# Hybrid convolution and state-space layers, differential attention, and a mixture of experts

A Trainium2 kernel in raw Bass, and a series of changes to it. Each change is traced through the code, then its result is given.

The trunk streams 159 weight units through four slots: SyncE loads a unit, ScalarE makes its high part, GpSimd the low part, and TensorE multiplies the parts into PSUM. Token tiles are normalized, transposed on TensorE into banks 4 to 7, and split by ScalarE and VectorE into high and low parts before they serve as operands. The expert part scatters token rows into slots in DRAM and runs a loop of up to 14 passes, each handling up to 160 rows of one expert in eleven rounds of gate, up and down matmuls. Weights rotate through four slots, token rows for the next pass are loaded and transposed during the current one, and results are stored, gathered back and added to the residual. Hand-written semaphores with counted thresholds order all engines and DMAs.

## The inputs

The reference program's inputs, by name, type and shape:

~~~text
x: float32 [1, 512, 1024]
even_norm_mix: float32 [1, 1024]
even_w_in: float32 [1, 1024, 5392]
even_conv_w: float32 [1, 3, 1024]
ssd_conv_w: float32 [1, 4, 1280]
ssd_conv_b: float32 [1, 1280]
ssd_dt_bias: float32 [1, 16]
ssd_a_log: float32 [1, 16]
ssd_d: float32 [1, 16]
ssd_norm_g: float32 [1, 1024]
even_w_out: float32 [1, 2048, 1024]
even_norm_ffn: float32 [1, 1024]
ffn_w_gate: float32 [1, 1024, 2816]
ffn_w_up: float32 [1, 1024, 2816]
ffn_w_down: float32 [1, 2816, 1024]
odd_norm_mix: float32 [1, 1024]
attn_w_qkv: float32 [1, 1024, 3072]
attn_q_norm: float32 [1, 64]
attn_k_norm: float32 [1, 64]
attn_lambda_q1: float32 [1, 64]
attn_lambda_k1: float32 [1, 64]
attn_lambda_q2: float32 [1, 64]
attn_lambda_k2: float32 [1, 64]
attn_sub_norm: float32 [1, 128]
attn_w_o: float32 [1, 1024, 1024]
odd_norm_ffn: float32 [1, 1024]
moe_w_router: float32 [1, 1024, 8]
moe_w_gate: float32 [1, 8, 1024, 2816]
moe_w_up: float32 [1, 8, 1024, 2816]
moe_w_down: float32 [1, 8, 2816, 1024]
~~~

## The kernel

This version passes the check below. Parts that the changes do not touch are left out, as marked.

~~~python
import math
import numpy as np
import concourse.bass as bass
from concourse import mybir
F32 = mybir.dt.float32
F32R = mybir.dt.float32r
I32 = mybir.dt.int32
U32 = mybir.dt.uint32
ALU = mybir.AluOpType
ACT = mybir.ActivationFunctionType
AX = mybir.AxisListType
P = 128
D = 1024
SEQ = 512
NT = SEQ // P
KD = D // P
EPS = 1e-6
SSD_HEADS, SSD_HD, SSD_N = 16, 64, 64
GROUP_HEADS = SSD_HEADS // 2
XBC_TILES = (D + 4 * SSD_N) // P
COL_CG, COL_HV, COL_Z, COL_XBC = D, 2 * D, 3 * D, 4 * D
COL_END = 4 * D + XBC_TILES * P + SSD_HEADS
HEADS, HD = 16, 64
PAIRS = HEADS // 2
SCALE = 1.0 / math.sqrt(HD)
LAMBDA_INIT = 0.8 - 0.6 * math.exp(-0.3)
NEG = -1e30
FF = 2816
FT = FF // P
HALF_FT = FT // 2
HALF_UNITS = (HALF_FT + 1) // 2
E = 8
CAP = 160
MAXPASS = (2 * SEQ + E * (CAP - 1)) // CAP
ROUNDS = FT // 2
WSLOTS = 4
EARLY = WSLOTS - 1
WIDTHS = (112, 128, 136, 144, CAP)
RAW_SLOTS = 4
HL_SLOTS = 4
AHEAD = 3
UNIT = KD * P
U_XBC = 0
U_DT = U_XBC + XBC_TILES
U_Z = U_DT + 1
U_A = U_Z + 8
U_OUT = U_A + 3 * KD
U_FF = U_OUT + 16
FF_HALF = 2 * HALF_FT + 2 * HALF_UNITS
U_QKV = U_FF + 2 * FF_HALF
U_WO = U_QKV + 24
N_UNITS = U_WO + 8
G_Z, G_OUT, G_DOWN, G_QKV, G_WO = 0, 2, 4, 8, 14
R_CONV, R_SCONV, R_SBIAS = 0, 3 * KD, 3 * KD + 4 * XBC_TILES
N_ROWS = R_SBIAS + XBC_TILES
def build_trunk(nc, t, y_dram, h_slots):
    base = (nc.sbuf_base + 63) // 64 * 64
    top = nc.sbuf_usable_end
    def place(name, shape, dtype, offset):
        n = int(np.prod(shape[1:])) * 4
        assert base + offset + n <= top, (name, base + offset + n - top)
        return nc.alloc_sbuf_tensor_at(name, shape, dtype, offset=base + offset), offset + n
# ... lines 63 to 125 left out
    ps = nc.alloc_psum_tensor("ps", [P, 8, 512], F32)
    def flat(ap):
        return ap.bitcast(F32)
    sems = {}
    def sem(name):
        sems[name] = nc.alloc_semaphore(name)
        return sems[name]
# ... lines 133 to 164 left out
    def feature_unit(w, c):
        return w[:, c:c + P].rearrange("(k p) n -> p k n", p=P), (KD, P)
    def token_unit(w, k0, c, n=2):
        return w[k0 * P:(k0 + n) * P, c:c + 512].rearrange("(k p) n -> p k n", p=P), (n, 512)
# ... lines 169 to 184 left out
    def size(u):
        return units[u][1][0] * units[u][1][1]
# ... lines 187 to 203 left out
    def load_expert_round(sp, e, r):
        wg, wu, wd = w_slots[r % WSLOTS]
        c = slice(2 * P * r, 2 * P * (r + 1))
        for dst, src in ((wg, t["moe_w_gate"][0][e, :, c]), (wu, t["moe_w_up"][0][e, :, c]),
                         (wd, t["moe_w_down"][0][e, c, :])):
            sp.dma_start(dst[:], src.rearrange("(k p) n -> p k n", p=P)).then_inc(w_in[r % WSLOTS], 16)
    block = nc.Block()
    block.__enter__()
    @block.sync
    def _(sp):
        rows = [(t["even_conv_w"][0].rearrange("j (f p) -> (j f) p", p=P), R_CONV, 3 * KD),
                (t["ssd_conv_w"][0].rearrange("j (f p) -> (j f) p", p=P), R_SCONV, 4 * XBC_TILES),
                (t["ssd_conv_b"].rearrange("o (f p) -> (o f) p", p=P), R_SBIAS, XBC_TILES)]
        for tt in range(NT):
            sp.dma_start(x_sb[:, tt, :], t["x"][0, tt * P:(tt + 1) * P, :]).then_inc(x_in[tt], 16)
        sp.dma_start(gain[:], gains[0][0].partition_broadcast(P)).then_inc(gain_in, 16)
        for src, r, n in rows:
            sp.dma_start(rows_sb[r:r + n, :], src).then_inc(rows_in, 16)
        for i, name in enumerate(("ssd_dt_bias", "ssd_a_log", "ssd_d")):
            sp.dma_start(small[:, 16 * i:16 * i + 16], t[name][0].partition_broadcast(P)).then_inc(small_in, 16)
        def load(u):
            src, (k, n) = units[u]
            if u >= RAW_SLOTS:
                sp.wait_ge(lo_done, u - RAW_SLOTS + 1)
            sp.dma_start(raw[:, u % RAW_SLOTS, 0:k * n].rearrange("p (k n) -> p k n", k=k),
                         src).then_inc(unit_in[u % RAW_SLOTS], 16)
        def load_gain(k):
            sp.wait_ge(h_ready, NT * k)
            sp.dma_start(gain[:], gains[k][0].partition_broadcast(P)).then_inc(gain_in, 16)
        zero_blocks = [(rows, r) for r in range(0, y_dram.shape[0], P) for rows in (y_dram, h_slots)]
        for u in range(N_UNITS):
            load(u)
            if U_XBC + 5 <= u:
                if u == U_XBC + 5:
                    sp.wait_ge(zero_ready, 1)
                for rows, r in zero_blocks[2 * (u - U_XBC - 5):2 * (u - U_XBC - 4)]:
                    m = min(P, rows.shape[0] - r)
                    sp.dma_start(rows[r:r + m, :], mix[0:m, 0:D // P, :].rearrange("p a b -> p (a b)")
                                 ).then_inc(y_zeroed, 16)
            if u == U_A:
                load_gain(1)
            if u == U_OUT + 8:
                load_gain(2)
            if u == U_FF + 8:
                load_gain(3)
            if u == U_FF + 2 * FF_HALF - 6:
                sp.wait_ge(ff_lo_done, FT)
                sp.dma_start(trig[:], t["rope"].rearrange("(t p) a c -> p t a c", p=P)).then_inc(att_in, 16)
                for i, name in enumerate(("attn_q_norm", "attn_k_norm", "attn_lambda_q1", "attn_lambda_k1",
                                          "attn_lambda_q2", "attn_lambda_k2")):
                    sp.dma_start(att_small[:, HD * i:HD * i + HD],
                                 t[name][0].partition_broadcast(P)).then_inc(att_in, 16)
                sp.dma_start(small[:, 63:64], t["attn_sub_norm"].rearrange("o d -> d o")).then_inc(att_in, 16)
                sp.dma_start(w_router[:], t["moe_w_router"][0].rearrange("(k p) e -> p k e", p=P)).then_inc(moe_in, 16)
        load_gain(4)
        sp.wait_ge(turned, 40)
        for r in range(EARLY):
            load_expert_round(sp, 0, r)
    @block.tensor
    def _(pe):
        def begin_unit(u):
            pe.wait_ge(lo_done, u + 1)
        def feature_out(u, bank, xh, xl):
            begin_unit(u)
            s = u % HL_SLOTS
            for k in range(KD):
                wh, wl = w_hi[:, s, k * P:(k + 1) * P], w_lo[:, s, k * P:(k + 1) * P]
                pe.matmul(ps[:, bank, :], wh, xh[:, k, :], start=(k == 0), stop=False)
                pe.matmul(ps[:, bank, :], wh, xl[:, k, :], start=False, stop=False)
                last = pe.matmul(ps[:, bank, :], wl, xh[:, k, :], start=False, stop=(k == KD - 1))
            last.then_inc(unit_used, 1)
        def token_out(g, u0, depth, source, between=None):
            b0 = 4 * (g % 2)
            for i in range((depth + 1) // 2):
# ... lines 278 to 289 left out
                last.then_inc(unit_used, 1)
        def of(hi, lo, k0=0):
            return lambda k, tt: (hi[:, k - k0, tt * P:(tt + 1) * P], lo[:, k - k0, tt * P:(tt + 1) * P])
        def turn(n, tt, source):
            pe.wait_ge(h_ready, NT * n + tt + 1)
            for half in range(2):
                i = 8 * n + 2 * tt + half
                bank = 4 + (2 * tt + half) % 4
                if 2 * tt + half >= 4:
                    pe.wait_ge(lo_ev, i - 3)
                for j in range(4):
                    c = (4 * half + j) * P
                    mm = pe.transpose(ps[:, bank, j * P:(j + 1) * P], source(tt)[:, c:c + P], ident[:])
                mm.then_inc(turned, 1)
        def normed_tile(tt):
            return normed[tt % 2]
        def turned_parts(n, tt):
            pe.wait_ge(lo_ev, 8 * n + 2 * tt + 2)
        def first_features(n, u0):
            turn(n, 0, normed_tile)
            turn(n, 1, normed_tile)
            for half in range(2):
                turned_parts(n, 2 * half + 1)
                cut = slice(256 * half, 256 * half + 256)
                for i in range(4):
# ... lines 315 to 325 left out
                    elif i < 2:
                        turn(n, 2 + i, normed_tile)
        def first_tokens(n, u0, source, hi, lo):
            turn(n, 0, source)
            turn(n, 1, source)
# ... lines 331 to 348 left out
        pe.wait_ge(rows_in, 48)
        pe.transpose(ps[:, 5, 0:N_ROWS], rows_sb[0:N_ROWS, :], ident[0:N_ROWS, 0:N_ROWS]).then_inc(rows_turned, 1)
        first_features(0, U_XBC)
        for f in range(4, XBC_TILES):
# ... lines 353 to 363 left out
        def ssd_first(c):
# ... lines 365 to 372 left out
            for f in range(KD):
                pe.transpose(ps[:, 3 + f // 4, (f % 4) * P:(f % 4 + 1) * P], xbcT[:, f, ts], ident[:])
            pe.transpose(ps[:, 5, 0:P], xbcT[:, KD, ts], ident[:]).then_inc(xs_turned, 1)
            d = dts[:, 1, c * 16:c * 16 + 16]
            pe.matmul(ps[:, 5, 128:144], t_incl[:], d, start=True, stop=True)
# ... lines 378 to 387 left out
        def decay_sums(c, h):
            pe.wait_ge(dtri_ready, 4 * c + h + 1)
            if h >= 2:
                pe.wait_ge(seg_exp, 4 * c + h - 1)
            pe.matmul(ps[:, 6 + h % 2, :], t_gt[:], dtri[:, h % 2].rearrange("p a b -> p (a b)"),
                      start=True, stop=True).then_inc(seg_done, 1)
# ... lines 394 to 413 left out
        for a in range(KD):
# ... lines 415 to 429 left out
            (ssd_second if a % 2 else ssd_first)(a // 2)
        def turn_y(i, tile):
            if (i, tile) == (0, NT - 1):
                pe.wait_ge(y_evac, NT)
            if i in (1, 2) and tile in (1, 3):
                turn(1, 2 * i - 2 + tile // 2, lambda tt: zs[:, tt, :])
            if (i, tile) == (4, 0):
                turned_parts(1, NT - 1)
        pe.wait_ge(bg_used, KD)
        pe.wait_ge(ya_lo, KD)
        def mixed(k, tt):
            return of(act_b_hi, act_b_lo)(k, tt) if k < KD else of(act_a_hi, act_a_lo, KD)(k, tt)
# ... lines 442 to 480 left out
        N = len(items)
# ... lines 482 to 517 left out
    def _(act):
        made = [0]
        def high_parts(upto):
            while made[0] <= min(upto, N_UNITS - 1):
                u = made[0]
                act.wait_ge(unit_in[u % RAW_SLOTS], 16 * (u // RAW_SLOTS + 1))
                if u >= HL_SLOTS:
                    act.wait_ge(unit_used, u - HL_SLOTS + 1)
                act.activation(w_hi[:, u % HL_SLOTS, 0:size(u)], raw[:, u % RAW_SLOTS, 0:size(u)],
                               ACT.Copy).then_inc(hi_done, 1)
                made[0] += 1
        def after(u):
            high_parts(u + AHEAD)
            act.wait_ge(unit_used, u + 1)
        def root_mean_squares(k, tile_ready):
            for tt in range(NT):
                tile_ready(tt)
                act.drain()
                act.activation(squares, x_sb[:, tt, :], ACT.Square,
                               accum_out=stat[:, 8 * k + tt:8 * k + tt + 1])
                act.drain()
                act.activation(stat[:, 8 * k + 4 + tt:8 * k + 5 + tt], stat[:, 8 * k + tt:8 * k + tt + 1], ACT.Sqrt,
                               scale=1.0 / D, bias=stat[:, 60:61]).then_inc(rms_done, 1)
        def turned_high(n, hi, u0, scale=1.0):
            for tt in range(NT):
                if tt == 1:
                    high_parts(u0 + AHEAD)
                for half in range(2):
                    i = 8 * n + 2 * tt + half
                    act.wait_ge(turned, i + 1)
                    act.activation(hi[:, 4 * half:4 * half + 4, tt * P:(tt + 1) * P],
                                   ps[:, 4 + (2 * tt + half) % 4, :].rearrange("p (a b) -> p a b", a=4),
                                   ACT.Copy, scale=scale).then_inc(hi_ev, 1)
        def load_root_table():
            act.activation(stat[:, 62:63], stat[:, 60:61], ACT.Sqrt)
        squares = ps[:, 0:2, :].rearrange("p a b -> p (a b)")
        act.wait_ge(pads_ready, 1)
        load_root_table()
        root_mean_squares(0, lambda tt: act.wait_ge(x_in[tt], 16))
        high_parts(AHEAD - 1)
        turned_high(0, act_a_hi, 0)
        for f in range(XBC_TILES + 1):
            if f < XBC_TILES:
                after(U_XBC + f)
                if f >= 2:
                    act.wait_ge(xbc_conv, f - 1)
                act.activation(xbc_in[:, f % 2, 3:515], ps[:, f % 4, :], ACT.Copy).then_inc(xbc_evac, 1)
            if f >= 1:
                act.wait_ge(xbc_conv, f)
                act.activation(xbcT[:, f - 1, :], xbc_acc[:, (f - 1) % 2, :], ACT.Silu).then_inc(xbc_silu, 1)
        after(U_DT)
        act.activation(dt_rows[:], ps[:, 4, :], ACT.Copy).then_inc(dt_evac, 1)
        for g in range(2):
            high_parts(U_Z + 4 * g + AHEAD)
            if g == 0:
                high_parts(U_Z + 4)
            after(U_Z + 4 * g + 3)
            for tt in range(NT):
                act.activation(zs[:, tt, 512 * g:512 * g + 512], ps[:, 4 * g + tt, :], ACT.Silu).then_inc(z_evac, 1)
        act.wait_ge(dt_abs, 1)
        act.activation(dts[:, 3, :], dts[:, 2, :], ACT.Exp, scale=-1.0)
        act.activation(small[:, 48:64], small[:, 16:32], ACT.Exp).then_inc(dt_exp, 1)
        def ssd_first(c):
            act.wait_ge(xs_turned, c + 1)
# ... lines 582 to 586 left out
            act.wait_ge(ssd_small, c + 1)
            act.activation(b_tok[:], ps[:, 5, 0:P], ACT.Copy).then_inc(xs_evac, 1)
            if c >= 1:
                act.wait_ge(y_evac, c)
# ... lines 591 to 596 left out
        def decays(c, h):
            act.wait_ge(seg_done, 4 * c + h + 1)
            act.activation(mix[:, 4 * h:4 * h + 4, :], ps[:, 6 + h % 2, :].rearrange("p (a b) -> p a b", a=4),
                           ACT.Exp).then_inc(seg_exp, 1)
        def ssd_second(c):
            act.wait_ge(y_evac, c + 1)
            for g in range(2):
                act.activation(xw[:, 512 * g:512 * g + 512], zs[:, c, 512 * g:512 * g + 512], ACT.Square,
                               accum_out=stat[:, 40 + 2 * c + g:41 + 2 * c + g])
            act.drain().then_inc(y_sq, 1)
        for a in range(KD):
            after(U_A + 3 * a)
            if a >= 1:
                act.wait_ge(cghv_ready, a)
            act.activation(cg_sb, ps[:, 0, :], ACT.Copy).then_inc(cg_evac, 1)
            if a % 2:
                decays(a // 2, 2)
            high_parts(U_A + 3 * a + 2 + AHEAD)
            if a % 2:
                decays(a // 2, 3)
            act.wait_ge(unit_used, U_A + 3 * a + 3)
            act.wait_ge(bg_used, a + 1)
            act.activation(act_b_hi[:, a, :], conv_acc, ACT.Copy).then_inc(ya_hi, 1)
            (ssd_second if a % 2 else ssd_first)(a // 2)
        high_parts(U_OUT + AHEAD)
        act.drain()
        act.activation(stat[:, 48:56], stat[:, 40:48], ACT.Sqrt, scale=2.0 / D,
                       bias=stat[:, 60:61]).then_inc(y_rms, 1)
        high_parts(U_OUT + 1 + AHEAD)
        turned_high(1, act_a_hi, U_OUT)
        for g in range(2):
            for i in range(8):
                high_parts(U_OUT + 8 * g + i + AHEAD)
        load_root_table()
        act.wait_ge(unit_used, U_FF)
        root_mean_squares(1, lambda tt: act.wait_ge(acc_evac, 5 + tt))
        turned_high(2, act_a_hi, U_FF)
        for half in range(2):
            u0 = U_FF + half * FF_HALF
            for f in range(HALF_FT):
                n = half * HALF_FT + f
                after(u0 + 2 * f)
                if n >= 2:
                    act.wait_ge(ff_mul, n - 1)
                act.activation(ff_gate[:, n % 2, :], ps[:, 2 * (n % 2), :], ACT.Silu).then_inc(ff_silu, 1)
                high_parts(u0 + 2 * f + 1 + AHEAD)
                act.wait_ge(ff_mul, n + 1)
                if half and f == 0:
                    act.wait_ge(unit_used, u0)
                act.activation(ff_hi[:, f, :], ff_val[:, n % 2, :], ACT.Copy).then_inc(ff_hi_done, 1)
            for i in range(2 * HALF_UNITS):
                high_parts(u0 + 2 * HALF_FT + i + AHEAD)
        load_root_table()
        root_mean_squares(2, lambda tt: act.wait_ge(acc_evac, 21 + tt))
        turned_high(3, act_a_hi, U_QKV)
        act.wait_ge(lam_exp, 1)
        act.activation(head_ss[:, 34:36], head_ss[:, 32:34], ACT.Exp).then_inc(lam_exp, 1)
        for g in range(6):
            for i in range(4):
                high_parts(U_QKV + 4 * g + i + AHEAD)
            act.wait_ge(unit_used, U_QKV + 4 * g + 4)
            if g < 4:
                for tt in range(NT):
                    n = 4 * g + tt
                    if n >= 1:
                        act.wait_ge(qk_rms, n)
                    act.activation(sq_tmp[:], ps[:, 4 * (g % 2) + tt, :], ACT.Square).then_inc(qk_sq, 1)
                    act.wait_ge(qk_rms, n + 1)
                    act.activation(head_ss[:, 8:16], head_ss[:, 0:8], ACT.Sqrt, scale=1.0 / HD,
                                   bias=stat[:, 60:61]).then_inc(qk_root, 1)
            else:
                for tt in range(NT):
                    act.activation(v_tok[:, tt, 512 * (g - 4):512 * (g - 4) + 512], ps[:, 4 * (g % 2) + tt, :],
                                   ACT.Copy).then_inc(v_evac, 1)
        for n in range(16):
            act.wait_ge(qk_turned, n + 1)
            act.activation((qT, kT)[n // 8][:, n % 8, :], ps[:, n % 4, :], ACT.Copy).then_inc(qk_evac, 1)
        items = [(pair, i) for pair in range(PAIRS) for i in reversed(range(NT))]
        N = len(items)
        for n in range(N + 3):
# ... lines 677 to 686 left out
            if 2 <= n < N + 2:
# ... lines 688 to 690 left out
                if n >= 4:
                    act.wait_ge(heads_out, n - 3)
                act.activation(diffT[:, n % 2, 0:w], ps[:, 4 + n % 2, 0:w], ACT.Copy).then_inc(diffT_ready, 1)
            if n >= 3:
                pair, i = items[n - 3]
                act.wait_ge(heads_evac, n - 2)
                act.drain()
                act.activation(sq_tmp[:, 0:P], o_tok[:, i, pair * P:(pair + 1) * P], ACT.Square,
                               accum_out=head_ss[:, 8 * i + pair:8 * i + pair + 1])
        act.drain()
        act.activation(head_ss[:, 32:64], head_ss[:, 0:32], ACT.Sqrt, scale=1.0 / P,
                       bias=stat[:, 60:61]).then_inc(o_rms, 1)
        turned_high(4, act_b_hi, U_WO, small[:, 63:64])
        for i in range(8):
            high_parts(U_WO + i + AHEAD)
    @block.gpsimd
    def _(pool):
        made = [0]
        def low_parts(upto):
            while made[0] <= min(upto, N_UNITS - 1):
                u = made[0]
                pool.wait_ge(hi_done, u + 1)
                pool.tensor_tensor(w_lo[:, u % HL_SLOTS, 0:size(u)], raw[:, u % RAW_SLOTS, 0:size(u)],
                                   flat(w_hi[:, u % HL_SLOTS, 0:size(u)]), ALU.subtract).then_inc(lo_done, 1)
                made[0] += 1
        pool.memset(ones[:], 1.0)
        pool.memset(ident[:], 0.0)
        pool.drain()
        pool.affine_select(ident[:], ident[:], [[-1, P]], ALU.not_equal, 1.0, base=0, channel_multiplier=1)
        pool.affine_select(t_incl[:], ones[:], [[1, P]], ALU.is_ge, 0.0, base=0, channel_multiplier=-1)
        pool.affine_select(t_gt[:], ones[:], [[-1, P]], ALU.is_gt, 0.0, base=0, channel_multiplier=1)
# ... lines 722 to 724 left out
        low_parts(U_A + AHEAD - 1)
        def heads(ap, lo, n):
            return ap[:, lo:lo + n].unsqueeze(2).to_broadcast([P, n, SSD_HD])
        def ssd_first(c):
# ... lines 729 to 742 left out
        def log_decays(c, h):
            d = dts[:, 1, c * 16 + 4 * h:c * 16 + 4 * h + 4]
            if 4 * c + h >= 2:
                pool.wait_ge(seg_done, 4 * c + h - 1)
            pool.tensor_tensor(dtri[:, h % 2], t_incl[:].unsqueeze(1).to_broadcast([P, 4, P]),
                               d.unsqueeze(2).to_broadcast([P, 4, P]), ALU.mult).then_inc(dtri_ready, 1)
        def ssd_second(c):
            pool.wait_ge(ssd_out, c + 1)
            pool.tensor_tensor(xw[:].rearrange("p (h d) -> p h d", h=SSD_HEADS),
                               xs[:].rearrange("p (h d) -> p h d", h=SSD_HEADS),
                               heads(small, 32, 16), ALU.mult).then_inc(dx_ready, 1)
        pool.wait_ge(small_in, 48)
        pool.wait_ge(dt_ready, 1)
# ... lines 756 to 779 left out
    def _(dve):
        def norm(k):
# ... lines 782 to 794 left out
            turned_low(n, NT - 1, act_a_hi, act_a_lo)
        def turned_low(n, tt, hi, lo, scale=1.0):
            for half in range(2):
                dve.wait_ge(hi_ev, 8 * n + 2 * tt + half + 1)
                dve.scalar_tensor_tensor(lo[:, 4 * half:4 * half + 4, tt * P:(tt + 1) * P],
                                         ps[:, 4 + (2 * tt + half) % 4, :].rearrange("p (a b) -> p a b", a=4), scale,
                                         flat(hi[:, 4 * half:4 * half + 4, tt * P:(tt + 1) * P]),
                                         ALU.mult, ALU.subtract).then_inc(lo_ev, 1)
        def col(r):
            return cols[:, r:r + 1]
        def add_to_x(g, last_unit, c0):
            dve.wait_ge(unit_used, last_unit + 1)
            for tt in range(NT):
                xx = x_sb[:, tt, c0:c0 + 512]
                dve.tensor_tensor(xx, ps[:, 4 * (g % 2) + tt, :], xx, ALU.add).then_inc(acc_evac, 1)
# ... lines 810 to 816 left out
        for f in range(XBC_TILES):
# ... lines 818 to 823 left out
            for j in range(1, 4):
                dve.drain()
                ins = dve.scalar_tensor_tensor(acc, src[:, j:j + 512], w[j], acc, ALU.mult, ALU.add)
            ins.then_inc(xbc_conv, 1)
        T16 = NT * SSD_HEADS
        dve.wait_ge(dt_turned, 1)
# ... lines 830 to 860 left out
        def ssd_first(c):
            dve.wait_ge(es_ready, c + 1)
            for g in range(2):
                dve.tensor_tensor(cbm[:, g, :], ps[:, 5, 192 + P * g:192 + P * g + P], t_incl[:], ALU.mult)
            dve.drain()
            weigh(c, 0)
            weigh(c, 1)
        def weigh(c, h):
            dve.wait_ge(seg_exp, 4 * c + h + 1)
            m = mix[:, 4 * h:4 * h + 4, :]
            dve.tensor_tensor(m, m, cbm[:, h // 2, :].unsqueeze(1).to_broadcast([P, 4, P]),
                              ALU.mult).then_inc(mix_ready, 1)
        def ssd_second(c):
            def grouped(ap):
                return ap.rearrange("p (h d) -> p h d", h=GROUP_HEADS)
            def spread(rows, lo):
                return es[rows, lo:lo + 8].unsqueeze(2).to_broadcast([rows.stop - rows.start, 8, SSD_HD])
            every = slice(0, P)
# ... lines 879 to 924 left out
        for c in range(NT):
            for g in range(2):
                z = zs[:, c, 512 * g:512 * g + 512]
                ins = dve.scalar_tensor_tensor(z, z, stat[:, 48 + 2 * c + g:49 + 2 * c + g],
                                               gain[:, 512 * g:512 * g + 512], ALU.mult, ALU.mult)
            ins.then_inc(h_ready, 1)
            if c >= 1:
                turned_low(1, c - 1, act_a_hi, act_a_lo)
# ... lines 933 to 936 left out
        for half in range(2):
            u0 = U_FF + half * FF_HALF
            for f in range(HALF_FT):
                n = half * HALF_FT + f
                dve.wait_ge(unit_used, u0 + 2 * f + 2)
                dve.wait_ge(ff_silu, n + 1)
                if n >= 2:
# ... lines 944 to 999 left out
        N = len(items)
# ... lines 1001 to 1035 left out
        for tt in range(NT):
# ... lines 1037 to 1039 left out
            if tt >= 1:
                turned_low(4, tt - 1, act_b_hi, act_b_lo, small[:, 63:64])
        turned_low(4, NT - 1, act_b_hi, act_b_lo, small[:, 63:64])
        for g in range(2):
            add_to_x(G_WO + g, U_WO + 4 * g + 3, 512 * g)
    block.__exit__(None, None, None)
    return dict(x_sb=x_sb, sem=sem, place=place, ps=ps, gain=gain, gain_in=gain_in, ident=ident, ones=ones,
                t_incl=t_incl, stat=stat, w_slots=w_slots, w_in=w_in, moe_in=moe_in, w_router=w_router,
                rt=rt, idx=idx, top_i=top_i, pass_t=pass_t, load_expert_round=load_expert_round)
def build_experts(nc, out, y_dram, h_slots, x_sb, sem, place, ps, gain, gain_in, ident, ones, t_incl, stat,
                  w_slots, w_in, moe_in, w_router, rt, idx, top_i, pass_t, load_expert_round):
    CAP2 = CAP - P
    o = 4 * NT * D * 4
    hT, _ = place("hT", [P, KD, SEQ], F32, o)
    xT, o = place("xT", [P, KD, CAP], F32, o)
    xT_next, o = place("xT_next", [P, KD, CAP], F32, o)
    hid, o = place("hid", [P, FT, CAP], F32, o)
    silu_g, o = place("silu_g", [P, 2, CAP], F32, o)
    yT, o = place("yT", [P, KD, CAP], F32, o)
    x_rows, o = place("x_rows", [P, D], F32, o)
    x_rows2, o = place("x_rows2", [P, D], F32, o)
    y_rows, o = place("y_rows_sb", [P, D], F32, o)
    y_rows2, o = place("y_rows2_sb", [P, D], F32, o)
    h_tok, o = place("h_tok", [P, NT, D], F32, o)
    assert o <= 8 * NT * D * 4
    y_got, _ = place("y_got", [P, 2 * NT, D], F32, NT * D * 4)
    def cut(lo, n):
        return rt[:, lo:lo + n]
    ss, logits, tops = cut(0, 16), cut(16, 32), cut(48, 32)
    chosen, onehot = cut(80, 8), cut(96, 64)
    sel, rank, cnt = cut(160, 32), cut(192, 32), cut(224, 8)
    nb, end, first = cut(232, 8), cut(240, 8), cut(248, 8)
    slot_f, gate, iota_e, iota_w, ones8 = cut(256, 8), cut(264, 8), cut(272, 8), cut(280, 16), cut(296, 8)
    held, step_held = cut(304, 8), cut(312, 8)
    work, gdiff = cut(320, 64), cut(384, 12)
    pass_e, pass_n, pass_k = cut(400, 16), cut(416, 16), cut(432, 16)
    steps = cut(448, 128)
    slot_i, slot_y, npass_i = idx[:, 0:8], idx[:, 8:16], idx[:, 16:17]
    eps = stat[:, 60:61]
    rms, h_made = sem("moe_rms"), sem("h_made")
    h_turned, hT_made, routed = sem("h_turned"), sem("hT_made"), sem("routed")
    gate_diff, gate_exp, sel_made, ranked = sem("gate_diff"), sem("gate_exp"), sem("sel_made"), sem("ranked")
    slots_made, passes_made, scattered = sem("slots_made"), sem("passes_made"), sem("scattered")
    rows_got, pool_step = sem("rows_got"), sem("pool_step")
    x_turned, x_copied, xT_made = sem("x_turned"), sem("x_copied"), sem("xT_made")
    tile_done, silu_done, hid_made = sem("tile_done"), sem("silu_done"), sem("hid_made")
    down_done, acc_read = sem("down_done"), sem("acc_read")
    y_turned, y_copied, y_stored, y_free = sem("y_turned"), sem("y_copied"), sem("y_stored"), sem("y_free")
    y_back = [sem(f"y_back{i}") for i in range(2 * NT)]
    out_made, out_stored = sem("out_made"), sem("out_stored")
    def uses(s):
        return (ROUNDS - s + WSLOTS - 1) // WSLOTS
    def last_use(s):
        return s + WSLOTS * (uses(s) - 1)
    def n_passes(eng):
        return eng.value_load(npass_i[0:1, :], min_val=E, max_val=MAXPASS)
    block = nc.Block()
    block.__enter__()
    @block.sync
    def _(sp):
        sp.wait_ge(scattered, 16 * 2 * NT)
        sp.dma_start(x_rows[:], h_slots[0:P, :]).then_inc(rows_got, 16)
        sp.dma_start(x_rows2[0:CAP2, :], h_slots[P:CAP, :]).then_inc(rows_got, 16)
        sp.wait_ge(passes_made, 1)
        n = n_passes(sp)
        with sp.Fori(0, MAXPASS) as w:
            with sp.If(w < n):
                e = sp.value_load(pass_t[0:1, 0, bass.ds(w, 1)], min_val=0, max_val=E - 1)
                for r in range(EARLY, ROUNDS):
                    s = r % WSLOTS
                    free = r - WSLOTS + 1 + ROUNDS if r >= WSLOTS else last_use(s) + 1
                    sp.wait_ge(down_done, w * ROUNDS + free)
                    load_expert_round(sp, e, r)
                    if r == EARLY:
                        sp.wait_ge(x_turned, w * 2 + 2)
                        sp.dma_start(x_rows[:], h_slots[bass.ds(w * CAP + CAP, P), :]).then_inc(rows_got, 16)
                        sp.dma_start(x_rows2[0:CAP2, :], h_slots[bass.ds(w * CAP + CAP + P, CAP2), :]
                                     ).then_inc(rows_got, 16)
                    if r == 5:
                        sp.wait_ge(y_copied, w * 2 + 2)
                        sp.dma_start(y_dram[bass.ds(w * CAP, P), :], y_rows[:]).then_inc(y_stored, 16)
                        sp.dma_start(y_dram[bass.ds(w * CAP + P, CAP2), :], y_rows2[0:CAP2, :]).then_inc(y_stored, 16)
                    if r == 9:
                        sp.wait_ge(y_stored, w * 32 + 32)
                        sp.sem_inc(y_free, 1)
            with sp.If(w < n - 1):
                e = sp.value_load(pass_t[0:1, 0, bass.ds(w + 1, 1)], min_val=0, max_val=E - 1)
                for r in range(EARLY):
                    sp.wait_ge(down_done, w * ROUNDS + (ROUNDS + last_use(r) + 1))
                    load_expert_round(sp, e, r)
        sp.wait_ge(y_copied, 2 * n + 2)
        sp.dma_start(y_dram[bass.ds(n * CAP, P), :], y_rows[:]).then_inc(y_stored, 16)
        sp.dma_start(y_dram[bass.ds(n * CAP + P, CAP2), :], y_rows2[0:CAP2, :]).then_inc(y_stored, 16)
        for tt in range(NT):
            sp.wait_ge(out_made, tt + 1)
            sp.dma_start(out[0, tt * P:(tt + 1) * P, :], x_sb[:, tt, :]).then_inc(out_stored, 16)
        sp.wait_ge(out_stored, 16 * NT)
    @block.tensor
    def _(pe):
# ... lines 1139 to 1162 left out
        for u in range(NT):
            mm = pe.matmul(ps[:, 5, 32:40], ones[:], sel[:, 8 * u:8 * u + 8], start=(u == 0), stop=(u == NT - 1))
        mm.then_inc(ranked, 1)
        def turn_x_main():
            for k in range(KD):
                mm = pe.transpose(ps[:, 6 + k // 4, (k % 4) * P:(k % 4 + 1) * P], x_rows[:, k * P:(k + 1) * P], ident[:])
            mm.then_inc(x_turned, 1)
        def turn_x_rest():
            for k in range(KD):
                mm = pe.transpose(ps[:, 6, k * CAP2:(k + 1) * CAP2], x_rows2[0:CAP2, k * P:(k + 1) * P],
                                  ident[0:CAP2, 0:CAP2])
            mm.then_inc(x_turned, 1)
        def turn_y(lo, n):
            for k in range(KD):
                mm = pe.transpose(ps[0:n, 6 + k // 4, (k % 4) * P:(k % 4 + 1) * P], yT[:, k, lo:lo + n], ident[:])
            mm.then_inc(y_turned, 1)
        pe.wait_ge(rows_got, 32)
        turn_x_main()
        pe.wait_ge(x_copied, 1)
        turn_x_rest()
        pe.wait_ge(passes_made, 1)
        n = n_passes(pe)
        def one_pass(w, width):
            def hidden(f):
                s = (f // 2) % WSLOTS
                c = (f % 2) * P
                b = 3 + f % 3
                if f % 2 == 0:
                    pe.wait_ge(w_in[s], w * (48 * uses(s)) + 48 * (f // 2 // WSLOTS + 1))
                pe.wait_ge(hid_made, w * FT + (FT, FT - 2, FT - 1)[f] if f < 3 else w * FT + (FT + f - 2))
                for i in range(2):
                    for k in range(KD):
                        mm = pe.matmul(ps[:, b, i * CAP:i * CAP + width], w_slots[s][i][:, k, c:c + P],
                                       xT[:, k, 0:width], start=(k == 0), stop=(k == KD - 1))
                mm.then_inc(tile_done, 1)
            def down(r):
                pe.wait_ge(hid_made, w * FT + (FT + 2 * r + 2))
                for f in (2 * r, 2 * r + 1):
                    for d in range(KD):
                        mm = pe.matmul(ps[:, d // 3, (d % 3) * CAP:(d % 3) * CAP + width],
                                       w_slots[r % WSLOTS][2][:, f % 2, d * P:(d + 1) * P], hid[:, f, 0:width],
                                       start=(f == 0 and d % 3 == 0), stop=(f == FT - 1), skip_group_check=True)
                mm.then_inc(down_done, 1)
            pe.wait_ge(xT_made, w + 1)
            for r in range(ROUNDS):
                if r == 7:
                    pe.wait_ge(x_copied, w * 2 + 3)
                hidden(2 * r)
                hidden(2 * r + 1)
                if r == 1:
                    pe.wait_ge(acc_read, w + 1)
                    pe.wait_ge(x_copied, w * 2 + 2)
                    turn_y(0, P)
                if r == 2:
                    pe.wait_ge(y_copied, w * 2 + 1)
                    turn_y(P, CAP2)
                if r == 5:
                    pe.wait_ge(y_copied, w * 2 + 2)
                    pe.wait_ge(rows_got, w * 32 + 64)
                    turn_x_main()
                if r == 7:
                    turn_x_rest()
                if r >= 1:
                    down(r - 1)
            down(ROUNDS - 1)
        with pe.Fori(0, MAXPASS) as w:
            with pe.If(w < n):
                kind = pe.value_load(pass_t[0:1, 1, bass.ds(w, 1)], min_val=0, max_val=len(WIDTHS) - 1)
                for i, width in enumerate(WIDTHS):
                    with pe.If(kind == i):
                        one_pass(w, width)
        pe.wait_ge(acc_read, n + 1)
        turn_y(0, P)
        pe.wait_ge(y_copied, 2 * n + 1)
        turn_y(P, CAP2)
    @block.scalar
    def _(act):
        squares = ps[:, 6:8, :].rearrange("p a b -> p (a b)")
        for tt in range(NT):
            act.drain()
            act.activation(squares, x_sb[:, tt, :], ACT.Square, accum_out=ss[:, tt:tt + 1])
        act.drain()
        act.activation(ss[:, 4:8], ss[:, 0:4], ACT.Sqrt, scale=1.0 / D, bias=eps).then_inc(rms, 1)
        for i in range(2 * NT):
            act.wait_ge(h_turned, i + 1)
            act.activation(hT[:, 4 * (i % 2):4 * (i % 2) + 4, (i // 2) * P:(i // 2 + 1) * P],
                           ps[:, i % 4, :].rearrange("p (a b) -> p a b", a=4), ACT.Copy).then_inc(hT_made, 1)
        act.wait_ge(gate_diff, 1)
        act.activation(gdiff[:, 4:8], gdiff[:, 0:4], ACT.Exp).then_inc(gate_exp, 1)
        act.wait_ge(passes_made, 1)
        n = n_passes(act)
        def copy_y(dst, rows):
            for h in range(2):
                ins = act.activation(dst[0:rows, 512 * h:512 * h + 512], ps[0:rows, 6 + h, :], ACT.Copy)
            ins.then_inc(y_copied, 1)
        with act.Fori(0, MAXPASS) as w:
            with act.If(w < n):
                for f in range(FT):
                    act.wait_ge(tile_done, w * FT + f + 1)
                    act.wait_ge(hid_made, w * FT + (f + FT - 1))
                    act.activation(silu_g[:, f % 2, :], ps[:, 3 + f % 3, 0:CAP], ACT.Silu).then_inc(silu_done, 1)
                    if f == 4:
                        act.wait_ge(y_turned, w * 2 + 1)
                        act.wait_ge(y_free, w + 1)
                        copy_y(y_rows, P)
                    if f == 6:
                        act.wait_ge(y_turned, w * 2 + 2)
                        copy_y(y_rows2, CAP2)
        act.wait_ge(y_turned, 2 * n + 1)
        act.wait_ge(y_free, n + 1)
        copy_y(y_rows, P)
        act.wait_ge(y_turned, 2 * n + 2)
        copy_y(y_rows2, CAP2)
    @block.gpsimd
    def _(pool):
        pool.wait_ge(slots_made, 1)
        for j in range(2 * NT):
            pool.indirect_dma_start(h_slots, bass.IndirectOffsetOnAxis(ap=slot_i[:, j:j + 1], axis=0),
                                    h_tok[:, j % NT, :], None).then_inc(scattered, 16)
        pool.wait_ge(passes_made, 1)
        n = n_passes(pool)
        pool.wait_ge(y_stored, 32 * n + 32)
        pool.sem_inc(pool_step, 1)
        for j in range(2 * NT):
            pool.indirect_dma_start(y_got[:, j, :], None, y_dram,
                                    bass.IndirectOffsetOnAxis(ap=slot_y[:, j:j + 1], axis=0)).then_inc(y_back[j], 16)
    @block.vector
    def _(dve):
        dve.memset(yT[:], 0.0)
        dve.memset(ones8, 1.0)
        dve.wait_ge(rms, 1)
        dve.reciprocal(ss[:, 4:8], ss[:, 4:8])
        dve.drain()
# ... lines 1296 to 1374 left out
        def copy_x_main():
            for h in range(2):
                ins = dve.tensor_copy(xT_next[:, 4 * h:4 * h + 4, 0:P], ps[:, 6 + h, :].rearrange("p (a b) -> p a b", a=4))
            ins.then_inc(x_copied, 1)
        def copy_x_rest():
            dve.tensor_copy(xT_next[:, :, P:CAP], ps[:, 6, 0:KD * CAP2].rearrange("p (a b) -> p a b", a=KD)
                            ).then_inc(x_copied, 1)
        dve.wait_ge(x_turned, 1)
        copy_x_main()
# ... lines 1384 to 1407 left out
        for tt in range(NT):
            for k in range(2):
# ... lines 1410 to 1412 left out
                ins = dve.scalar_tensor_tensor(x_sb[:, tt, :], y_got[:, j, :], gate[:, j:j + 1], x_sb[:, tt, :],
                                               ALU.mult, ALU.add)
            ins.then_inc(out_made, 1)
    block.__exit__(None, None, None)
INPUTS = ["x", "even_norm_mix", "even_w_in", "even_conv_w", "ssd_conv_w", "ssd_conv_b", "ssd_dt_bias", "ssd_a_log",
# ... lines 1418 to 1421 left out
def build(nc, t, out):
    y_dram = nc.dram_tensor("y_rows", ((MAXPASS + 1) * CAP, D), F32, kind="Internal").ap()
    h_slots = nc.dram_tensor("h_slots", ((MAXPASS + 1) * CAP, D), F32, kind="Internal").ap()
    build_experts(nc, out, y_dram, h_slots, **build_trunk(nc, t, y_dram, h_slots))
def rope_table():
    inv = (1.0 / (10000.0 ** (np.arange(0, HD, 2, dtype=np.float32) / HD))).astype(np.float32)
    ang = np.arange(SEQ, dtype=np.float32)[:, None] * inv[None, :]
    return np.stack([np.cos(ang), np.sin(ang)], axis=1).astype(np.float32)
def kernel(**inputs):
# ... lines 1431 to 1434 left out
    for name in INPUTS:
        a = np.ascontiguousarray(inputs[name])
        arrays[f"in_{name}"] = a
        t[name] = nc.dram_tensor(f"in_{name}", a.shape, mybir.dt.from_np(a.dtype), kind="ExternalInput").ap()
    arrays["in_rope"] = rope_table()
    t["rope"] = nc.dram_tensor("in_rope", (SEQ, 2, HD // 2), F32, kind="ExternalInput").ap()
    out = nc.dram_tensor("out_x", (1, SEQ, D), F32, kind="ExternalOutput").ap()
# ... lines 1442 to 1444 left out
~~~

## The check

Each version is built for the chip and then run in the instruction-level simulator with its race detector on. The run must end, and the outputs must be finite and agree with the reference within bounds. A version can fail by a data race (a PSUM bank conflict among them), a semaphore race, a deadlock, NaN or inf, wrong values, a read of memory that it has not written, or a refusal by the build. The simulator fills memory that was never written with NaN and refuses most reads of bytes that still belong to an earlier tile.

## Change 1, to the kernel above

~~~diff
--- before.py
+++ after.py
@@ -618,12 +618,10 @@
             act.wait_ge(bg_used, a + 1)
             act.activation(act_b_hi[:, a, :], conv_acc, ACT.Copy).then_inc(ya_hi, 1)
             (ssd_second if a % 2 else ssd_first)(a // 2)
-        high_parts(U_OUT + AHEAD)
         act.drain()
         act.activation(stat[:, 48:56], stat[:, 40:48], ACT.Sqrt, scale=2.0 / D,
                        bias=stat[:, 60:61]).then_inc(y_rms, 1)
-        high_parts(U_OUT + 1 + AHEAD)
-        turned_high(1, act_a_hi, U_OUT)
+        turned_high(1, act_a_hi, 0)
         for g in range(2):
             for i in range(8):
                 high_parts(U_OUT + 8 * g + i + AHEAD)
~~~

The change removes the two `high_parts` calls around the `y_rms` activation and passes 0 as `u0` to `turned_high(1, ...)`, so units `U_OUT + 3` and `U_OUT + 4` are split only afterwards. Two things are to be checked: whether every transpose issued through `turn_y` needs no unit beyond `U_OUT + 2`, and whether `stat[:, 40:48]` is complete when the `Sqrt` reads it.

The last trip of the loop over `a` runs `high_parts(U_A + 3 * a + 2 + AHEAD)` with `a` = 7, which is 19 + 21 + 2 + 3 = 45. `U_OUT` is 43, so units through `U_OUT + 2` are split already. `turn_y` calls `turn(1, ...)` only under `if i in (1, 2) and tile in (1, 3):`, where `i` numbers the group's units. Token tiles 0 and 1 are turned at unit 44, tiles 2 and 3 at unit 45, so `turned` goes from 8 to 16 without unit 46. The call `high_parts(0 + AHEAD)` inside `turned_high` finds `made[0]` at 46 and does nothing. Unit 46 follows in the next loop and needs `unit_used` at 43, which ScalarE has already waited for at `a` = 7.

`ssd_second` writes columns `40 + 2 * c + g`, for `c` 0 to 3 and `g` 0 to 1, through `accum_out` on ScalarE. The `Sqrt` follows on that engine, and the kept `act.drain()` stands directly before it. The Trainium skill's PSUM page says that a drain waits until the engine is fully idle, so all eight sums are written.

Verdict: it passes the check.

Result: the version passed the check.

## Change 2, to the kernel above

~~~diff
--- before.py
+++ after.py
@@ -35,7 +35,7 @@
 ROUNDS = FT // 2
 WSLOTS = 4
 EARLY = WSLOTS - 1
-WIDTHS = (112, 128, 136, 144, CAP)
+WIDTHS = (128, 132, 138, 144, 152, CAP)
 RAW_SLOTS = 4
 HL_SLOTS = 4
 AHEAD = 3
@@ -1055,6 +1055,8 @@
     xT_next, o = place("xT_next", [P, KD, CAP], F32, o)
     hid, o = place("hid", [P, FT, CAP], F32, o)
     silu_g, o = place("silu_g", [P, 2, CAP], F32, o)
+    place_no, _ = place("place_no", [P, CAP], F32, 4 * NT * D * 4 + KD * SEQ * 4)
+    pick, _ = place("pick", [P, NT, CAP], F32, 4 * NT * D * 4 + KD * SEQ * 4 + 4 * CAP)
     yT, o = place("yT", [P, KD, CAP], F32, o)
     x_rows, o = place("x_rows", [P, D], F32, o)
     x_rows2, o = place("x_rows2", [P, D], F32, o)
@@ -1086,6 +1088,7 @@
     down_done, acc_read = sem("down_done"), sem("acc_read")
     y_turned, y_copied, y_stored, y_free = sem("y_turned"), sem("y_copied"), sem("y_stored"), sem("y_free")
     y_back = [sem(f"y_back{i}") for i in range(2 * NT)]
+    hid_clear, places_ready, pick_made, picked = sem("hid_clear"), sem("places_ready"), sem("pick_made"), sem("picked")
     out_made, out_stored = sem("out_made"), sem("out_stored")
     def uses(s):
         return (ROUNDS - s + WSLOTS - 1) // WSLOTS
@@ -1097,9 +1100,6 @@
     block.__enter__()
     @block.sync
     def _(sp):
-        sp.wait_ge(scattered, 16 * 2 * NT)
-        sp.dma_start(x_rows[:], h_slots[0:P, :]).then_inc(rows_got, 16)
-        sp.dma_start(x_rows2[0:CAP2, :], h_slots[P:CAP, :]).then_inc(rows_got, 16)
         sp.wait_ge(passes_made, 1)
         n = n_passes(sp)
         with sp.Fori(0, MAXPASS) as w:
@@ -1110,7 +1110,8 @@
                     free = r - WSLOTS + 1 + ROUNDS if r >= WSLOTS else last_use(s) + 1
                     sp.wait_ge(down_done, w * ROUNDS + free)
                     load_expert_round(sp, e, r)
-                    if r == EARLY:
+                    if r == EARLY + 1:
+                        sp.wait_ge(scattered, 16 * 2 * NT)
                         sp.wait_ge(x_turned, w * 2 + 2)
                         sp.dma_start(x_rows[:], h_slots[bass.ds(w * CAP + CAP, P), :]).then_inc(rows_got, 16)
                         sp.dma_start(x_rows2[0:CAP2, :], h_slots[bass.ds(w * CAP + CAP + P, CAP2), :]
~~~

The change replaces `WIDTHS`, declares `place_no`, `pick` and four semaphores, removes the loads of `x_rows` and `x_rows2` before the pass loop, and moves the in-loop loads one round later. Two things are to be checked: whether `pass_t` names a width that covers each pass's rows, and whether `rows_got` reaches 32 before anything that depends on the tensor engine's first `turn_x_main` must happen.

`WIDTHS` has six ascending entries ending in `CAP`. The branches come from `enumerate(WIDTHS)` and the load is bounded by `len(WIDTHS) - 1`, so kinds 0 to 5 each have a branch. TensorE stops before it takes any of them.

`rows_got` now gains its 16 + 16 only from the two loads under `if r == EARLY + 1:`, round 4 of a pass. TensorE executes `pe.wait_ge(rows_got, 32)` ahead of its pass loop. Before SyncE reaches the loads in pass 0 it waits for `down_done` at 4 - 4 + 1 + 11 = 12. Round 4 refills slot 0, which round 0 of the same pass uses until `down(0)`, and `down` runs only inside `one_pass`, behind the `rows_got` wait.

So SyncE waits for TensorE's `down(0)`, and TensorE waits for SyncE's loads with `rows_got` at 0. A second circle lies just behind: the loads also need `x_turned` at 2, and both increments come from `turn_x_main` and `turn_x_rest`, after that same wait. VectorE at `x_turned`, ScalarE at `tile_done` and GpSimd at `y_stored` stay held. The kernel deadlocks.

Verdict: it deadlocks.

Result: the version deadlocked.

~~~text
DeadlockException: Deadlock detected!
simulate(): machine quiescent with 40 timeline(s) still parked — deadlock:
  core 0 I-13540: parked on SemWait { wait: SyncWait { sync_type: semaphore, id: 204, ant_name: Some("tile_done"), wait_mode: sem_ge_reg, wait_value: None, wait_reg: Some("Activation_tmp_13536") }, receive_overhead_ns: 4 }
  core 0 I-13762: parked on SemWait { wait: SyncWait { sync_type: semaphore, id: 211, ant_name: Some("y_stored"), wait_mode: sem_ge_reg, wait_value: None, wait_reg: Some("Pool_tmp_13759") }, receive_overhead_ns: 8 }
  core 0 I-13905: parked on SemWait { wait: SyncWait { sync_type: semaphore, id: 201, ant_name: Some("x_turned"), wait_mode: sem_ge_imm, wait_value: Some(1), wait_reg: None }, receive_overhead_ns: 7 }
[cut]
~~~

## Change 3, to the kernel above

~~~diff
--- before.py
+++ after.py
@@ -35,7 +35,7 @@
 ROUNDS = FT // 2
 WSLOTS = 4
 EARLY = WSLOTS - 1
-WIDTHS = (112, 128, 136, 144, CAP)
+WIDTHS = (128, 132, 138, 144, 152, CAP)
 RAW_SLOTS = 4
 HL_SLOTS = 4
 AHEAD = 3
@@ -1055,6 +1055,8 @@
     xT_next, o = place("xT_next", [P, KD, CAP], F32, o)
     hid, o = place("hid", [P, FT, CAP], F32, o)
     silu_g, o = place("silu_g", [P, 2, CAP], F32, o)
+    place_no, _ = place("place_no", [P, CAP], F32, o)
+    pick, _ = place("pick", [P, NT, CAP], F32, o + 4 * CAP)
     yT, o = place("yT", [P, KD, CAP], F32, o)
     x_rows, o = place("x_rows", [P, D], F32, o)
     x_rows2, o = place("x_rows2", [P, D], F32, o)
@@ -1241,19 +1243,20 @@
         for tt in range(NT):
             act.drain()
             act.activation(squares, x_sb[:, tt, :], ACT.Square, accum_out=ss[:, tt:tt + 1])
-        act.drain()
-        act.activation(ss[:, 4:8], ss[:, 0:4], ACT.Sqrt, scale=1.0 / D, bias=eps).then_inc(rms, 1)
+            act.drain()
+            act.activation(ss[:, 4 + tt:5 + tt], ss[:, tt:tt + 1], ACT.Sqrt, scale=1.0 / D, bias=eps).then_inc(rms, 1)
         for i in range(2 * NT):
             act.wait_ge(h_turned, i + 1)
             act.activation(hT[:, 4 * (i % 2):4 * (i % 2) + 4, (i // 2) * P:(i // 2 + 1) * P],
                            ps[:, i % 4, :].rearrange("p (a b) -> p a b", a=4), ACT.Copy).then_inc(hT_made, 1)
         act.wait_ge(gate_diff, 1)
         act.activation(gdiff[:, 4:8], gdiff[:, 0:4], ACT.Exp).then_inc(gate_exp, 1)
+        act.activation(ss[:, 8:12], gdiff[:, 0:4], ACT.Silu)
         act.wait_ge(passes_made, 1)
         n = n_passes(act)
-        def copy_y(dst, rows):
+        def copy_y(dst, rows, bank=6):
             for h in range(2):
-                ins = act.activation(dst[0:rows, 512 * h:512 * h + 512], ps[0:rows, 6 + h, :], ACT.Copy)
+                ins = act.activation(dst[0:rows, 512 * h:512 * h + 512], ps[0:rows, bank + h, :], ACT.Copy)
             ins.then_inc(y_copied, 1)
         with act.Fori(0, MAXPASS) as w:
             with act.If(w < n):
~~~

The change replaces `WIDTHS`, places `place_no` and `pick` over the region from `yT` on, takes the root per tile with one `rms` increment each, adds a `Silu` into `ss[:, 8:12]`, and gives `copy_y` a bank parameter. Two things are to be checked: whether `dve.wait_ge(rms, 1)` covers all of `ss[:, 4:8]` before the reciprocal, and whether `ss[:, 8:12]` holds no live value.

`ss` is `cut(0, 16)`, so `ss[:, 4:8]` is `rt[:, 4:8]`, one root per token tile. Each trip of ScalarE's loop now writes a single root, into `ss[:, 4 + tt:5 + tt]`, and adds 1 to `rms`, which therefore counts 1 to 4. VectorE still executes `dve.wait_ge(rms, 1)` and then `dve.reciprocal(ss[:, 4:8], ss[:, 4:8])`.

A count of 1 covers column 4 alone. Columns 5, 6 and 7 still need three more trips, each with a 1024-element `Square`, two drains and a `Sqrt`; by the Trainium skill's ScalarE page such a `Square` takes about 1 µs. In the expert block VectorE has only two memsets ahead of its wait, so the reciprocal reads columns 5 to 7 before `rt` has been written there. On a chip this is harmful too: it inverts stale values, and ScalarE later overwrites them with roots that are not inverted.

`ss[:, 8:12]` lies apart from columns 4 to 7 and ends before `logits` at column 16. Its `Silu` stands behind `act.wait_ge(gate_diff, 1)`, after the eight `hT` copies, so it comes later than the refused read.

Verdict: it reads memory that it has not written, or goes out of bounds.

Result: the version read memory that it had not written, or went out of bounds.

~~~text
RuntimeError: Attempt to read data for sbuf tensor rt_119 (id: 76) accessed memory that's potentially conflicting with
  - mix_73 (line 62, 
~~~

## Change 4, to the kernel above

~~~diff
--- before.py
+++ after.py
@@ -1172,14 +1172,10 @@
                 mm = pe.transpose(ps[:, 6, k * CAP2:(k + 1) * CAP2], x_rows2[0:CAP2, k * P:(k + 1) * P],
                                   ident[0:CAP2, 0:CAP2])
             mm.then_inc(x_turned, 1)
-        def turn_y(lo, n):
+        def turn_y(lo, n, bank=6):
             for k in range(KD):
-                mm = pe.transpose(ps[0:n, 6 + k // 4, (k % 4) * P:(k % 4 + 1) * P], yT[:, k, lo:lo + n], ident[:])
+                mm = pe.transpose(ps[0:n, bank + k // 4, (k % 4) * P:(k % 4 + 1) * P], yT[:, k, lo:lo + n], ident[:])
             mm.then_inc(y_turned, 1)
-        pe.wait_ge(rows_got, 32)
-        turn_x_main()
-        pe.wait_ge(x_copied, 1)
-        turn_x_rest()
         pe.wait_ge(passes_made, 1)
         n = n_passes(pe)
         def one_pass(w, width):
@@ -1218,7 +1214,7 @@
                     turn_y(P, CAP2)
                 if r == 5:
                     pe.wait_ge(y_copied, w * 2 + 2)
-                    pe.wait_ge(rows_got, w * 32 + 64)
+                    pe.wait_ge(rows_got, w * 32 + 32)
                     turn_x_main()
                 if r == 7:
                     turn_x_rest()
@@ -1233,11 +1229,10 @@
                         one_pass(w, width)
         pe.wait_ge(acc_read, n + 1)
         turn_y(0, P)
-        pe.wait_ge(y_copied, 2 * n + 1)
-        turn_y(P, CAP2)
+        turn_y(P, CAP2, 3)
     @block.scalar
     def _(act):
-        squares = ps[:, 6:8, :].rearrange("p a b -> p (a b)")
+        squares = ps[:, 4:6, :].rearrange("p a b -> p (a b)")
         for tt in range(NT):
             act.drain()
             act.activation(squares, x_sb[:, tt, :], ACT.Square, accum_out=ss[:, tt:tt + 1])
~~~

The change removes the tensor engine's transposes of `x_rows` and `x_rows2` before the pass loop, lowers its `rows_got` threshold, sends the last `turn_y` to bank 3 without its `y_copied` wait, and moves `squares` to banks 4 and 5. Two things are to be checked: whether the final `copy_y` reads the banks that `turn_y` wrote, and whether every wait on `x_turned` and `xT_made` can still be met.

The final `turn_y(P, CAP2, 3)` writes `ps[0:n, bank + k // 4, ...]`, which is banks 3 and 4, partitions 0 to 31. The final `copy_y(y_rows2, CAP2)` still reads `ps[0:rows, 6 + h, :]`, banks 6 and 7, where `turn_y(0, P)` put other rows. That is a fault in the values, but it lies after the pass loop, and pass 0 does not end.

`x_turned` is incremented in `turn_x_main` and `turn_x_rest`, whose remaining calls stand at `r == 5` and `r == 7` of `one_pass`. `one_pass` first waits for `xT_made` at 1. VectorE, a strict FIFO by the Trainium skill's TensorE page, stands at `dve.wait_ge(x_turned, 1)` ahead of `copy_x_main()`, so the tokens of pass 0 never reach `xT_next`.

VectorE thus needs a transpose that TensorE issues only in round 5, and TensorE needs VectorE's tokens before round 0. Past `xT_made`, `pe.wait_ge(x_copied, w * 2 + 2)` at `r == 1` needs both copies as well. SyncE waits for `x_turned` at 2 before it loads round 4's weights. The kernel deadlocks.

Verdict: it deadlocks.

Result: the version deadlocked.

~~~text
DeadlockException: Deadlock detected!
simulate(): machine quiescent with 8 timeline(s) still parked — deadlock:
  Core 0: DVE waits for PE, PE waits for DVE.
  The program has branches, so an instruction said to be still to come may never run.
  Core 0: DVE is stuck at I-13187 (TensorCopy, kernel.py:1372): x_turned (Sem201) is 0 and must be >= 1. PE I-9640 (Matmult, kernel.py:1168) adds 1 on each pass of its loop, and PE is stuck in that loop at I-13406; 9 more instructions would add to it.
  Core 0: PE is stuck at I-13406 (FusedRegOps, just before kernel.py:1191): xT_made (Sem203) is 0 and must be >= 1. DVE I-13192 (TensorCopy, kernel.py:1382) would add 1, but comes 4 instructions after I-13187, where DVE is stuck; 1 more instruction would add to it.
[cut]
~~~
